# A change to a kernel

A Trainium2 kernel in raw Bass. Each change is traced through the code before it is run; then its result is given, and at the end why.

## The inputs

From the reference program:

~~~python
D_MODEL = 1024
BATCH = 1
SEQ = 512
DEPTH = 1
CONV_WIDTH = 512
CONV_KERNEL = 31
N_HEADS = 8
QK_NOPE_DIM = 64
QK_ROPE_DIM = 32
V_HEAD_DIM = 64
Q_LORA_RANK = 384
KV_LORA_RANK = 256
ROPE_THETA = 10000.0
Q_BLOCK = 128
QK_HEAD_DIM = QK_NOPE_DIM + QK_ROPE_DIM
MLA_WIDTH = N_HEADS * V_HEAD_DIM
D_FF = 2816
FFN_KERNEL = 3
N_BRANCHES = 2
NORM_EPS = 1e-6
IN_SPLITS = (2 * CONV_WIDTH, Q_LORA_RANK, KV_LORA_RANK, QK_ROPE_DIM, N_BRANCHES * D_MODEL)
D_IN = 2 * CONV_WIDTH + Q_LORA_RANK + KV_LORA_RANK + QK_ROPE_DIM + N_BRANCHES * D_MODEL
ATT_HEADS = 8
ATT_HEAD_DIM = 128
KV_LATENT = 256
IDX_HEADS = 8
IDX_DIM = 64
TOPK_MAX = 256
ATT_SCALE = ATT_HEAD_DIM ** -0.5
INDEX_SCALE = (IDX_HEADS ** -0.5) * (IDX_DIM ** -0.5)
DN_HEADS = 8
DN_DK = 128
DN_DV = 128
CONV_WIDTH_2 = 4
CHUNK = 64
N_GROUPS = 4
EXPERTS_PER_GROUP = 8
N_EXPERTS = N_GROUPS * EXPERTS_PER_GROUP
EXPERT_TOPK = 2
EXPERT_FF = 512
MOE_BLOCK = 128
LN_EPS = 1e-5
RMS_EPS = 1e-6
N_IN = sum(COL_SIZES)
def setup_inputs(seed=0):
    out = dict(first_inputs(seed))
    for name, value in second_inputs(seed + 1).items():
        if name != "x":
            out[name + "_2"] = value
    return out
def setup_inputs(seed=0):
    import zlib
    import numpy as np
    out = dict(_drawn_inputs(seed))
    spreads = {}
    factors = {'norm1_g': 4.662,
     'conv_dw_b': 3.056,
     'conv_ln_g': 4.217,
     'conv_ln_b': 4.872,
     'b_conv_out': 3.364,
     'q_norm_g': 8.0,
     'kv_norm_g': 8.0,
     'norm2_g': 3.224,
     'ffn_dw_b': 3.06,
     'b_ada_2': 3.941,
     'kv_norm_g_2': 8.0,
     'dn_norm_g_2': 26.552}
    for name, (base, spread) in spreads.items():
        noise = np.random.default_rng([zlib.crc32(name.encode()), seed]).standard_normal(out[name].shape)
        drawn = base * np.exp(spread * noise) if base else spread * noise
        out[name] = jnp.asarray(drawn.astype(out[name].dtype))
    for name, factor in factors.items():
        out[name] = (out[name] * factor).astype(out[name].dtype)
    return out
~~~

## The kernel

This version passes the check below. Parts that the changes do not touch are left out, as marked.

~~~python
from contextlib import ExitStack
import numpy as np
import concourse.bass as bass
from concourse import mybir
ACT = mybir.ActivationFunctionType
ALU = mybir.AluOpType
AX = mybir.AxisListType
F32 = mybir.dt.float32
I32 = mybir.dt.int32
BF16 = mybir.dt.bfloat16
U32 = mybir.dt.uint32
P = 128
S = 512
TT = S // P
D = 1024
DT = D // P
# ... lines 17 to 26 left out
BANKS = 8
# ... lines 28 to 32 left out
SECOND_SUMS = 4
EARLY_MOD = 2
class Plan:
    def __init__(self):
# ... lines 37 to 41 left out
        self.holder = [None] * BANKS
        self.claimed = [0] * BANKS
# ... lines 44 to 46 left out
        self.rotation(range(BANKS))
# ... lines 48 to 58 left out
    def rotation(self, plain, pairs=()):
        self.plain = sorted(plain, key=lambda b: self.claimed[b])
        self.twins = sorted(pairs, key=lambda b: self.claimed[b])
# ... lines 62 to 67 left out
    def pair(self, first, second, blocks, between=lambda: None):
        self.align(CHUNK)
        at = self.weights(blocks[0] + blocks[1])
        bank = self.twins[0]
        self.twins = self.twins[1:] + [bank]
        for j, (name, i, engine) in enumerate((first, second)):
            self.pair_of[name, i] = len(self.pair_at)
            self.job(name, i, engine, shared=(at, CHUNK), bank=bank + j)
            if j == 0:
                between()
        self.pair_at.append(at)
    def job(self, name, i, engine, blocks=None, shared=None, bank=None):
        if bank is None:
            bank = self.plain[0]
            self.plain = self.plain[1:] + [bank]
        self.claim(name, i, bank)
        n = len(self.jobs)
        self.jobs.append((name, i, engine))
        self.number[name, i] = n
        self.count[engine] += 1
        self.emptied[name, i] = (engine, self.count[engine])
        if blocks is not None:
            at, many = self.weights(blocks), len(blocks)
        elif shared is not None:
            at, many = shared
        else:
            return
        self.first[name, i] = at
        for c in range(at // CHUNK, (at + many - 1) // CHUNK + 1):
            self.last_user[c] = n
def column_blocks(weight, rows, cols):
    return [(weight, k, cols) for k in range(rows // P)]
def span(a, n=P):
    return ("cols", a, n)
# ... lines 102 to 108 left out
def plan_first(p):
# ... lines 110 to 112 left out
    for t in range(CT):
        p.job("cgate", t, "act", column_blocks("w_in", D, span(CW + t * P)))
        p.job("cval", t, "dve", column_blocks("w_in", D, span(t * P)))
    for t in range(QR // P):
        p.job("qc", t, "act", column_blocks("w_in", D, span(2 * CW + t * P)))
    for t in range(KVR // P):
        p.job("kvc", t, "act", column_blocks("w_in", D, span(2 * CW + QR + t * P)))
    p.job("ssq", 0, "act")
    p.job("kr", 0, "dve", column_blocks("w_in", D, ("rope", None, kr)))
    p.job("sskv", 0, "act")
    for h in range(H1):
        base = h * (NOPE + ROPE)
        p.job("uq", h, "dve", column_blocks("w_uq", QR, ("rope", base, base + NOPE)))
    for i in range(H1 // 2):
        p.job("uk", i, "act", column_blocks("w_ukv", KVR, ("pair", 2 * i * P, (2 * i + 1) * P)))
# ... lines 128 to 141 left out
    for t in range(DT):
        p.job("g1", t, "act", column_blocks("w_in", D, span(g0 + t * P)))
        p.job("g2", t, "act", column_blocks("w_in", D, span(g0 + D + t * P)))
        p.job("mo", t, "dve", column_blocks("w_mla_out", H1 * VD, span(t * P)))
# ... lines 146 to 149 left out
    for t in range(DT):
        p.job("co", t, "dve", column_blocks("w_conv_out", CW, span(t * P)))
    for t in range(DT):
        p.job("wo", t, "dve", column_blocks("w_out", D, span(t * P)))
    p.job("ss2", 0, "act")
    p.job("fg", 0, "dve", column_blocks("w_ffn_up", D, span(0)))
    p.job("fu", 0, "dve", column_blocks("w_ffn_up", D, span(FF)))
    p.rotation((6, 7), (0, 2, 4))
    for t in range(1, FT):
        p.pair(("fg", t, "dve"), ("fu", t, "dve"),
               [column_blocks("w_ffn_up", D, span(at + t * P)) for at in (0, FF)])
    p.rotation(range(BANKS))
    for t in range(DT):
        p.job("fd", t, "dve", column_blocks("w_ffn_down", FF, span(t * P)))
    p.job("ssf", 0, "act")
def block_array(inputs, block):
# ... lines 166 to 168 left out
    name, k, cols = block
    w = inputs[name]
    w = w.reshape(-1, w.shape[-1])[k * P:(k + 1) * P]
    kind = cols[0]
    if kind == "cols":
        c = w[:, cols[1]:cols[1] + cols[2]]
        out[:, :c.shape[1]] = c
    elif kind == "rope":
        if cols[1] is not None:
            out[:, :NOPE] = w[:, cols[1]:cols[1] + NOPE]
        r, h = cols[2], ROPE // 2
# ... lines 180 to 182 left out
    elif kind == "pair":
        out[:, :64] = w[:, cols[1]:cols[1] + 64]
        out[:, 64:] = w[:, cols[2]:cols[2] + 64]
    elif kind == "head":
        out[:, :w.shape[1]] = w
    elif kind == "small":
        for j, at in enumerate((C_WI, C_A, C_B)):
            out[:, 8 * j:8 * j + 8] = w[:, at:at + 8]
    elif kind == "v":
        for j in range(2):
            h = 2 * cols[1] + j
# ... lines 194 to 225 left out
def vec_array(inputs):
    out = np.zeros((P, NVEC), np.float32)
    def put(name, a):
        at, n = VECS[name]
        out[:, at:at + n] = a
    def flat(name):
        return inputs[name].reshape(inputs[name].shape[-1])
    for name, n in (("norm1_g", 8), ("conv_dw_b", CT), ("conv_ln_g", CT), ("conv_ln_b", CT),
# ... lines 234 to 236 left out
        put(name, columns(flat(name), n))
    put("conv_dw_w", inputs["conv_dw_w"][0].reshape(CK, CT, P).transpose(2, 1, 0).reshape(P, -1))
    put("ffn_dw_w", inputs["ffn_dw_w"][0].reshape(3, 2 * FT, P).transpose(2, 1, 0).reshape(P, -1))
    put("conv_w_2", inputs["conv_w_2"][0].reshape(4, 24, P).transpose(2, 1, 0).reshape(P, -1))
    put("ln_g_2", columns(inputs["ln_g_2"][0, 0], 8))
    put("ln_b_2", columns(inputs["ln_b_2"][0, 0], 8))
    j = np.arange(P) % (ROPE // 2)
    freq = 1.0 / (np.float32(10000.0) ** (np.arange(0, ROPE, 2, dtype=np.float32) / ROPE))
    put("freq", freq.astype(np.float32)[j][:, None])
    row = np.arange(P)
    turn = np.where(row < 96, 0.25, np.where(row < 112, 0.5, 0.0))
    put("phase", (turn * TWO_PI).astype(np.float32)[:, None])
    put("turn", turn.astype(np.float32)[:, None])
    return out
class Core:
    def __init__(self, nc, ctx, plan, args):
# ... lines 253 to 255 left out
        self.ps = ctx.enter_context(nc.psum_tensor("banks", [P, BANKS, 512], F32))
        self.ring = self.sb("ring", [P, 4 * PART * P])
        self.ident = self.sb("ident", [P, P])
        self.ones = self.sb("ones", [P, P])
# ... lines 260 to 266 left out
        rows = nc.dram_tensor("expert_rows", [NB * SLOTS, D], F32, kind="Internal").ap()
# ... lines 268 to 276 left out
    def sem(self, name):
        if name not in self.sems:
            self.sems[name] = self.ctx.enter_context(self.nc.semaphore(name))
        return self.sems[name]
# ... lines 281 to 283 left out
    def view(self, at, *shape):
        n = int(np.prod(shape))
        assert at + n <= ARENA, (at, n)
        v = self.arena[:, at:at + n]
        if len(shape) == 2:
            return v.rearrange("p (a b) -> p a b", a=shape[0])
        if len(shape) == 3:
            return v.rearrange("p (a b c) -> p a b c", a=shape[0], b=shape[1])
        return v
    def bank(self, name, i):
        return self.ps[:, self.plan.banks[name, i], :]
    def reused(self, name, i):
        return self.plan.held[name, i] is not None
    def bank_free(self, name, i):
        return self.put_away(*self.plan.held[name, i])
# ... lines 299 to 315 left out
    def mixed(self, at=None):
        v = self.ring[:, 3 * PART * P:4 * PART * P] if at is None else self.arena[:, at:at + PART * P]
        return v.rearrange("p (j k s) -> p j k s", j=4, k=4)
# ... lines 319 to 323 left out
X_, H_, BIG_ = 0, 4096, 8192
# ... lines 325 to 344 left out
def weight_sums(c, v, n):
    at = c.plan.pair_at[n]
    w11, w12, w21, w22 = (c.weight(at + 4 * j, 4) for j in range(4))
    s1, s2, s4 = (c.summed(n, j) for j in range(3))
    v.wait_ge(*c.landed(at))
    if n >= 2:
        v.wait_ge(c.sem("pair_second"), n - 1)
    v.tensor_tensor(s1, w21, w22, ALU.add)
    v.drain()
    v.tensor_tensor(s2, s1, w11, ALU.subtract)
    v.tensor_tensor(w21, w11, w21, ALU.subtract)
    v.drain()
    v.tensor_tensor(s4, w12, s2, ALU.subtract).then_inc(c.sem("weight_sums"), 1)
def moving_sums(c, v, rows, mixed):
    b11, b12, b21, b22 = (rows[:, 4 * k:4 * k + 4, s * HALF_S:(s + 1) * HALF_S] for k in range(2) for s in range(2))
    t1, t2, t3, t4 = (mixed[:, j] for j in range(4))
# ... lines 361 to 366 left out
class Halves:
    def __init__(self, c, first, second, rows, mixed, sums):
        self.c, self.first, self.second = c, first, second
        self.n = c.plan.pair_of[first]
        self.at = c.plan.pair_at[self.n]
        self.rows, self.mixed, self.sums = rows, mixed, sums
        a, b = c.bank(*first), c.bank(*second)
        self.c11, self.c12 = a[:, 0:HALF_S], a[:, HALF_S:S]
        self.c21, self.c22 = b[:, 0:HALF_S], b[:, HALF_S:S]
# ... lines 376 to 380 left out
def pair_opens(c, pe, h, fresh):
    for name, i in (h.first, h.second):
        if c.reused(name, i):
            pe.wait_ge(*c.bank_free(name, i))
    if fresh:
        half = c.ones[:, :].bitcast(BF16)
# ... lines 387 to 389 left out
    pe.wait_ge(c.sem("weight_sums"), h.n + 1)
    pe.wait_ge(c.sem("moving_sums"), h.sums + 1)
    pair_product(pe, h.c12, c.summed(h.n, 0), h.mixed[:, 0]).then_inc(c.sem("pair_opened"), 1)
def pair_second(c, pe, h):
    pe.wait_ge(c.sem("pair_seeded"), h.n + 1)
    pe.wait_ge(c.sem("moving_sums"), h.sums + 3)
    pair_product(pe, h.c22, c.summed(h.n, 1), h.mixed[:, 1])
    pair_product(pe, h.c11, c.weight(h.at + 4, 4), h.rows[:, 4:8, 0:HALF_S]).then_inc(c.sem("pair_second"), 1)
def pair_third(c, pe, h):
    pe.wait_ge(c.sem("pair_upper"), h.n + 1)
    pair_product(pe, h.c22, c.weight(h.at + 8, 4), h.mixed[:, 2]).then_inc(c.sem("pair_third"), 1)
    pair_product(pe, h.c12, c.summed(h.n, 2), h.rows[:, 4:8, HALF_S:S]).then_inc(c.sem("job_done"), 1)
def pair_closes(c, pe, h):
    pe.wait_ge(c.sem("pair_lower"), h.n + 1)
    pe.wait_ge(c.sem("moving_sums"), h.sums + 4)
    pair_product(pe, h.c21, c.weight(h.at + 12, 4), h.mixed[:, 3]).then_inc(c.sem("job_done"), 1)
def pairs_pe(c, pe, pairs, fresh=3, closed=lambda j: None):
    pair_opens(c, pe, pairs[0], fresh > 0)
    for j, h in enumerate(pairs):
        pair_second(c, pe, h)
        if j:
            pair_closes(c, pe, pairs[j - 1])
            closed(j - 1)
        if j + 1 < len(pairs):
            pair_opens(c, pe, pairs[j + 1], j + 1 < fresh)
        pair_third(c, pe, h)
    pair_closes(c, pe, pairs[-1])
    closed(len(pairs) - 1)
def up_pairs(c):
    return [Halves(c, ("fg", t), ("fu", t), c.view(H_, DT, S), c.mixed(), 0) for t in range(1, FT)]
def pair_seeds(c, a, h):
    a.wait_ge(c.sem("pair_opened"), h.n + 1)
    a.activation(h.c22, h.c11, ACT.Copy)
    a.activation(c.aside(h.n), h.c12, ACT.Copy).then_inc(c.sem("pair_seeded"), 1)
def pair_upper(c, v, h):
    v.wait_ge(c.sem("pair_second"), h.n + 1)
    v.tensor_tensor(h.c12, h.c22, c.aside(h.n), ALU.add).then_inc(c.sem("pair_upper"), 1)
def pair_lower(c, v, h):
    v.wait_ge(c.sem("pair_third"), h.n + 1)
    v.tensor_copy(h.c21, h.c22)
    v.tensor_tensor(h.c22, h.c22, c.aside(h.n), ALU.add).then_inc(c.sem("pair_lower"), 1)
def first_pe(c, pe):
    x, h = c.view(X_, DT, S), c.view(H_, DT, S)
# ... lines 433 to 439 left out
    squares = [0, 0]
    def gemm(name, i, rhs, tiles, ready=None, since=0):
        if c.reused(name, i):
            pe.wait_ge(*c.bank_free(name, i))
        bank, at = c.bank(name, i), c.plan.first[name, i]
# ... lines 445 to 451 left out
    def column_sum(name, k, tiles):
        if k == 0 and c.reused(name, 0):
            pe.wait_ge(*c.bank_free(name, 0))
        squares[0] += 1
        pe.wait_ge(c.sem("squares"), squares[0])
        m = pe.matmul(c.bank(name, 0), c.ones[:, :], sq[:, k % 4, :], start=k == 0, stop=k == tiles - 1)
# ... lines 458 to 481 left out
    for t in range(TT):
        pe.wait_ge(*c.bank_free("v", t))
        bank = c.bank("v", t)
# ... lines 485 to 492 left out
    for i in range(n + 2):
        if i < n:
            hd, t = i // TT, i % TT
            pe.wait_ge(*c.bank_free("sc", i))
# ... lines 497 to 501 left out
        if 1 <= i <= n:
            pe.wait_ge(*c.bank_free("pt", i - 1))
# ... lines 504 to 508 left out
        if i >= 2:
            j = i - 2
            hd = j // TT
            pe.wait_ge(*c.bank_free("pv", j))
# ... lines 513 to 518 left out
    for t in range(TT):
        pe.wait_ge(*c.bank_free("ot", t))
        bank = c.bank("ot", t)
# ... lines 522 to 525 left out
    for t in range(DT):
# ... lines 527 to 530 left out
        if t == MEAN_AT:
            pe.wait_ge(*c.bank_free("cmean", 0))
            bank = c.bank("cmean", 0)
            pe.wait_ge(c.sem("conv"), CT)
            for k in range(CT):
                m = pe.matmul(bank, c.ones[:, :], cv[:, k, :], start=k == 0, stop=k == CT - 1)
# ... lines 537 to 550 left out
    pairs_pe(c, pe, up_pairs(c))
# ... lines 552 to 557 left out
def first_act(c, a):
    x, h = c.view(X_, DT, S), c.view(H_, DT, S)
# ... lines 560 to 567 left out
    def squares(source, tiles, before=lambda k: None, tables=False):
        for k in range(tiles):
# ... lines 570 to 575 left out
            a.activation(sq[:, k % 4, :], source(k), ACT.Square).then_inc(c.sem("squares"), 1)
# ... lines 577 to 579 left out
        bank = c.bank(name, 0)
        a.activation(rstd if out is None else out, bank, ACT.Sqrt, bias=eps, scale=1.0 / width) \
# ... lines 582 to 585 left out
    squares(lambda k: x[:, k, :], DT)
# ... lines 587 to 593 left out
        bank = c.bank("cgate", t)
# ... lines 595 to 597 left out
    for t in range(3):
        a.wait_ge(*c.finished("qc", t))
        bank = c.bank("qc", t)
        a.activation(sq[:, t, :], bank, ACT.Square).then_inc(c.sem("squares"), 1)
# ... lines 602 to 606 left out
        bank = c.bank("kvc", t)
# ... lines 608 to 610 left out
    for t in range(2):
        a.activation(sq[:, t, :], kvc[:, t, :], ACT.Square).then_inc(c.sem("squares"), 1)
# ... lines 613 to 616 left out
        bank = c.bank("uq", i)
# ... lines 618 to 621 left out
        bank = c.bank("uk", i)
# ... lines 623 to 626 left out
        bank = c.bank("v", t)
# ... lines 628 to 650 left out
        bank = c.bank("ot", t)
        a.activation(oT[:, :, t * P:(t + 1) * P], bank.rearrange("p (j q) -> p j q", j=TT), ACT.Copy) \
            .then_inc(c.emptied("act", "ot", t), 1)
    for t in range(DT):
        a.wait_ge(*c.finished("g1", t))
        bank = c.bank("g1", t)
        a.activation(c.view(G1_, DT, S)[:, t, :], bank, ACT.Sigmoid).then_inc(c.emptied("act", "g1", t), 1)
        a.wait_ge(*c.finished("g2", t))
        bank = c.bank("g2", t)
# ... lines 660 to 662 left out
        if t == MEAN_AT:
# ... lines 664 to 666 left out
            squares(lambda k: cv[:, k, :], CT, lambda k: a.wait_ge(c.sem("centred"), k + 1))
# ... lines 668 to 675 left out
    squares(lambda k: x[:, k, :], DT, lambda k: a.wait_ge(*c.put_away("wo", k)), True)
# ... lines 677 to 692 left out
    pair_seeds(c, a, ups[0])
    middle_tap("fg", 0)
    for t in range(1, FT):
        middle_tap("fu", t - 1)
        gate_silu(t - 1)
        if t + 1 < FT:
            pair_seeds(c, a, ups[t])
# ... lines 700 to 702 left out
    squares(lambda k: x[:, k, :], DT, lambda k: a.wait_ge(*c.put_away("fd", k)), True)
    a.wait_ge(c.sem("h2"), 2 * DT)
    root("ssf", D)
def first_dve(c, v):
    x, h = c.view(X_, DT, S), c.view(H_, DT, S)
# ... lines 708 to 753 left out
        bank = c.bank("cval", t)
# ... lines 755 to 784 left out
    bank = c.bank("kr", 0)
# ... lines 786 to 794 left out
        bank = c.bank("uq", i)
# ... lines 796 to 829 left out
        bank = c.bank("mo", t)
# ... lines 831 to 846 left out
        bank = c.bank("co", t)
# ... lines 848 to 854 left out
    for t in range(DT):
        v.wait_ge(*c.finished("wo", t))
        bank = c.bank("wo", t)
# ... lines 858 to 863 left out
        if t >= 6:
            weight_sums(c, v, ups[t - 6].n)
# ... lines 866 to 871 left out
    moving_sums(c, v, h, c.mixed())
# ... lines 873 to 878 left out
        bank = c.bank(name, t)
# ... lines 880 to 896 left out
    for t in range(1, FT):
        pair_upper(c, v, ups[t - 1])
        outer_taps("fu", t - 1)
        gated(t - 1)
        pair_lower(c, v, ups[t - 1])
        outer_taps("fg", t)
        if t + 2 < FT:
            weight_sums(c, v, ups[t + 1].n)
# ... lines 905 to 908 left out
        bank = c.bank("fd", t)
# ... lines 910 to 932 left out
IH, ID = 8, 64
# ... lines 934 to 941 left out
ALPHA = 2.0 ** 0.25
LN_EPS = 1e-5
SET_ASIDE = -1e30
FUTURE = -1e38
TAKEN = -3e38
C_QA = 0
C_CK = C_QA + HA * AD
C_QI = C_CK + CKV
C_KI = C_QI + IH * ID
C_WI = C_KI + ID
C_DN = C_WI + IH
C_A = C_DN + 3 * D
# ... lines 954 to 959 stand in the diff
    return {10: (0, 2), 11: (4, 6), 12: (1, 3), 13: (5, 7)}.get(i, ())
def queries_at(i):
    return {13: (0, 2), 14: (4, 6), 16: (1, 3), 17: (5, 7)}.get(i, ())
MIXERS = {"z": ("act", "w_in_2", C_Z), "ga": ("act", "w_in_2", C_G), "gd": ("act", "w_in_2", C_G + D),
          "ba": ("dve", "w_br_att_2", 0), "bd": ("dve", "w_br_dn_2", 0)}
MIX_PAIRS = [(("z", 2 * i), ("z", 2 * i + 1)) for i in range(DH // 2)] \
    + [(("ga", i), ("gd", i)) for i in range(DT)] \
    + [((n, 2 * i), (n, 2 * i + 1)) for n in ("ba", "bd") for i in range(DT // 2)]
# ... lines 968 to 973 stand in the diff
               "ba": (yT, c.mixed(BA_), h_sums + 4), "bd": (q, c.mixed(), h_sums + 8)}
    return [Halves(c, a, b, *sources[a[0]]) for a, b in MIX_PAIRS]
def turns_x(i):
    return i % 4 == 2 and i < HA * TT
def place(b):
    return b // 2 + 4 * (b % 2)
def plan_second(p):
    w = "w_in_2"
    p.job("ki", 0, "act", column_blocks(w, D, ("pair", C_KI, C_KI)))
    p.job("qi", 0, "act", column_blocks(w, D, span(C_QI)))
    p.job("kb", 0, "dve", shared=(p.first["ki", 0], 2 * DT))
    for t in range(1, 4):
        p.job("qi", t, "act", column_blocks(w, D, span(C_QI + t * P)))
    p.align(8)
    small = p.weights(column_blocks(w, D, ("small",)))
    for t in range(TT):
        p.job("sm", t, "act", shared=(small, 8))
    for t in range(2):
        p.job("ck", t, "act", column_blocks(w, D, span(C_CK + t * P)))
# ... lines 993 to 995 left out
    for h in range(HA):
        p.job("qa", h, "act", column_blocks(w, D, span(C_QA + h * P)))
# ... lines 998 to 1001 left out
        v = p.weights([("w_uv_2", (4 * f + j) * 2 + k, ("head",)) for k in range(2) for j in range(4)])
        for t in range(TT):
            p.job("vh", f * TT + t, "act", shared=(v, 8))
    n = HA * TT
    for i in range(n + 2):
        if i < n:
            p.job("s2", i, "dve")
        if 1 <= i <= n:
            p.job("p2", i - 1, "act")
        if i >= 2:
            p.job("o2", i - 2, "dve")
            if (i - 2) % HA == HA - 1:
                for f in range(2):
# ... lines 1015 to 1023 stand in the diff
        for b in decays_at(i):
            p.job("gb", b, "act")
            p.job("kk", b, "dve")
        for b in queries_at(i):
            p.job("qk", b, "dve")
    def merge_32(pair):
        for b in pair:
            p.job("P0", b, "dve")
        for b in pair:
            p.job("vt", b, "dve")
    def merge_32_done(pair):
        for b in pair:
            p.job("Y0", b, "act")
# ... lines 1037 to 1046 left out
        pair, ahead = (2 * t, 2 * t + 1), (2 * t + 2, 2 * t + 3)
# ... lines 1048 to 1065 left out
    p.rotation((6, 7), (0, 2, 4))
    for j, ((a, i), (b, k)) in enumerate(MIX_PAIRS):
        p.pair((a, i, MIXERS[a][0]), (b, k, MIXERS[b][0]),
               [column_blocks(MIXERS[n][1], D, span(MIXERS[n][2] + t * P)) for n, t in ((a, i), (b, k))])
        for t in turns_o(j):
            p.job("oT", t, "dve")
    p.rotation(range(BANKS))
    p.align(CHUNK)
    wo = p.weights([("w_out_2", k, span(j * P)) for k in range(DT) for j in range(DT)])
# ... lines 1075 to 1093 left out
QE_, ST_, MSK_ = BA_ + 8192, BA_ + 9216, BA_ + 10240
# ... lines 1095 to 1102 left out
AG_, AB_ = H_ + 2 * D, H_ + 3 * D
LN_S, MV_S, ROOT_S, RSTD_S = 0, 48, 56, 60
(WI_S, ARAW_S, G_S, BETA_S, CUM_S, LAST_S, EG_S, ET_S, EL_S, KB_S, NALOG_S, DTB_S, TMP_S, TMP2_S) = \
    (32 * i for i in range(14))
M8_S, NM_S, RSUM_S, RINV_S = 448, 472, 476, 480
SQ_S, SK_S, RK_S, BK_S, BV_S, SO_S = WI_S, ARAW_S, TMP_S, TMP2_S, NALOG_S, DTB_S
SMALL = 578
KB2_S = 576
def squares_view(c, i):
    return c.view((W_ + 1024, W_ + 1536, QE_, QE_ + 512)[i % 4], S)
def decay_view(c, b):
    return c.view(V_ + 512 * place(b), S)
def tokens(small, at):
    return small[:, at:at + 32].rearrange("p (t h) -> p t h", t=TT)
def sums(c, pe, name, tiles, source, counted, squares, used=True):
    pe.wait_ge(*c.bank_free(name[0], name[1]))
    bank = c.bank(name[0], name[1])
    for k in range(tiles):
        squares[0] += 1
        pe.wait_ge(c.sem(counted), squares[0])
        m = pe.matmul(bank, c.ones[:, :], source(k), start=k == 0, stop=k == tiles - 1)
        m.then_inc(c.sem("job_done") if k == tiles - 1 else c.sem("squares2_used"), 1)
def second_pe(c, pe):
    x, h = c.view(X_, DT, S), c.view(H_, DT, S)
# ... lines 1127 to 1131 left out
    done = c.sem("job_done")
    squares = [0]
    def gemm(name, i, rhs, tiles, ready=None):
        if c.reused(name, i):
            pe.wait_ge(*c.bank_free(name, i))
        bank, at = c.bank(name, i), c.plan.first[name, i]
# ... lines 1138 to 1148 left out
    pe.wait_ge(*c.bank_free("kb", 0))
# ... lines 1150 to 1154 left out
    m.then_inc(done, 1)
    for t in range(1, 4):
        gemm("qi", t, lambda k: h[:, k, :], DT, ready="h" if t == 1 else None)
    for t in range(TT):
        pe.wait_ge(*c.bank_free("sm", t))
        bank = c.bank("sm", t)
# ... lines 1161 to 1164 left out
        m.then_inc(done, 1)
    for t in range(2):
        gemm("ck", t, lambda k: h[:, k, :], DT)
    sums(c, pe, ("ssck", 0), 2, lambda k: sq[:, k, :], "squares2", squares)
    pe.wait_ge(*c.put_away("ki", 0))
    for i in range(3 * IH):
        t, hd = 1 + i // IH, i % IH
        r = 64 * (hd % 2)
        pe.wait_ge(*c.bank_free("is", i))
        bank = c.bank("is", i)
        pe.wait_ge(*c.put_away("qi", hd // 2))
        pe.matmul(bank[:, 0:(t + 1) * P], qi[r:r + 64, hd // 2, t * P:(t + 1) * P], ki[r:r + 64, 0:(t + 1) * P],
                  start=True, stop=True).then_inc(done, 1)
# ... lines 1178 to 1182 left out
    for i in range(2 * TT):
        f, t = i // TT, i % TT
        pe.wait_ge(*c.bank_free("vh", i))
        bank = c.bank("vh", i)
# ... lines 1187 to 1190 left out
        m.then_inc(done, 1)
    n = HA * TT
    for i in range(n + 2):
        if i < n:
            t, hd = i // HA, i % HA
            pe.wait_ge(*c.bank_free("s2", i))
# ... lines 1197 to 1199 left out
            pe.matmul(bank[:, 0:(t + 1) * P], qa[:, hd, t * P:(t + 1) * P], kh[:, hd, 0:(t + 1) * P],
                      start=True, stop=True).then_inc(done, 1)
        if 1 <= i <= n:
            j = i - 1
            pe.wait_ge(*c.bank_free("p2", j))
# ... lines 1205 to 1208 left out
            m.then_inc(done, 1)
        if i >= 2:
            j = i - 2
            t, hd = j // HA, j % HA
            pe.wait_ge(*c.bank_free("o2", j))
# ... lines 1214 to 1219 left out
            m.then_inc(done, 1)
            if hd == HA - 1:
                for f in range(2):
                    pe.wait_ge(*c.bank_free("y2", 2 * t + f))
# ... lines 1224 to 1228 left out
                    m.then_inc(done, 1)
        if turns_x(i):
            j = i // 4
            pe.wait_ge(*c.bank_free("xt", j))
# ... lines 1233 to 1238 left out
            m.then_inc(done, 1)
    tri = c.view(MSK_, 9, P)[:, TRI, :]
    g = tokens(c.small, G_S)
# ... lines 1242 to 1244 left out
        return range(4 * (b % 2), 4 * (b % 2) + 4)
    def each(name, b, f):
        pe.wait_ge(*c.bank_free(name, b))
        bank = c.bank(name, b)
        for j, hd in enumerate(heads(b)):
            m = f(bank[:, j * P:(j + 1) * P], j, hd)
        m.then_inc(done, 1)
    def mm(out, lhsT, rhs, start=True, stop=True):
        return pe.matmul(out, lhsT, rhs, start=start, stop=stop)
    def ts(b):
        return slice(b // 2 * P, b // 2 * P + P)
    def pairs(at, b):
# ... lines 1257 to 1283 stand in the diff
            each("kk", b, lambda o, j, hd: mm(o, k_[:, hd, ts(b)], k_[:, hd, ts(b)]))
        for b in queries_at(i):
            pe.wait_ge(c.sem("qkv_silu"), 8 + 4 * (b % 2) + 4)
            each("qk", b, lambda o, j, hd: mm(o, k_[:, hd, ts(b)], q[:, hd, ts(b)]))
    def merge_32(pair):
        for b in pair:
            pe.wait_ge(c.sem("unit"), 2 * TT)
            pe.wait_ge(c.sem("expanded"), b + 1)
            each("P0", b, lambda o, j, hd: mm(o, solved(M_, b)[:, j, :], pairs(Y0_, b)[:, j, :]))
        for b in pair:
            pe.wait_ge(c.sem("qkv_silu"), 16 + 4 * (b % 2) + 4)
            each("vt", b, lambda o, j, hd: pe.transpose(o, v_[:, hd, ts(b)], c.ident[:, :]))
    def merge_32_done(pair):
# ... lines 1297 to 1312 left out
        pair, ahead = (2 * t, 2 * t + 1), (2 * t + 2, 2 * t + 3)
# ... lines 1314 to 1348 left out
    pairs_pe(c, pe, mix_pairs(c, SECOND_SUMS), closed=turn_o)
    pe.wait_ge(*c.put_away("bd", DT - 1))
    htok = c.view(HTOK_, TT, D)
    def out_gemm(i):
        t, f = i // 2, i % 2
        pe.wait_ge(*c.bank_free("wo2", i))
        bank, at = c.bank("wo2", i), c.plan.first["wo2", i]
# ... lines 1356 to 1360 left out
        m.then_inc(done, 1)
    def turn_h3(t):
        for f in range(2):
            pe.wait_ge(*c.bank_free("ht", 2 * t + f))
# ... lines 1365 to 1369 left out
            m.then_inc(done, 1)
    def router(t):
        pe.wait_ge(*c.bank_free("rt", t))
        bank, turned = c.bank("rt", t), h3_turned(c, t)
# ... lines 1374 to 1378 left out
        m.then_inc(done, 1)
# ... lines 1380 to 1391 left out
    pe.wait_ge(*c.bank_free("rank", 0))
# ... lines 1393 to 1395 left out
    for t in range(TT):
        m = pe.matmul(ranks[:, t + 1:, :], c.ones[:, :], sel[:, t:t + 1, :].to_broadcast([P, TT - t, NE]),
                      start=False, stop=t == TT - 1)
    m.then_inc(done, 1)
def h3_turned(c, t):
    return c.view(H_ + t % 2 * D, DT, P)
def second_act(c, a):
    x, h = c.view(X_, DT, S), c.view(H_, DT, S)
# ... lines 1404 to 1408 left out
    sm = c.small
    sem = c.sem
    def put(name, i, out, func=ACT.Copy, cols=512, **kw):
        a.wait_ge(*c.finished(name, i))
        bank = c.bank(name, i)
        a.activation(out, bank[:, 0:cols], func, **kw).then_inc(c.emptied("act", name, i), 1)
# ... lines 1415 to 1419 left out
    for j, (name, out) in enumerate((("ki", ki), ("qi", qi[:, 0, :]))):
        a.wait_ge(c.sem("raw_scaled"), j + 1)
        put(name, 0, out, ACT.Identity, bias=sm[:, KB2_S + j:KB2_S + j + 1])
    for t in range(1, 4):
        put("qi", t, qi[:, t, :])
    for t in range(TT):
        a.wait_ge(*c.finished("sm", t))
        bank = c.bank("sm", t)
        if t == 0:
            a.wait_ge(c.sem("mod_rows"), 16)
        a.activation(tokens(sm, WI_S)[:, t, :], bank[:, 0:8], ACT.Copy, scale=INDEX_SCALE)
        a.activation(tokens(sm, ARAW_S)[:, t, :], bank[:, 8:16], ACT.Copy)
        a.activation(tokens(sm, BETA_S)[:, t, :], bank[:, 16:24], ACT.Sigmoid).then_inc(c.emptied("act", "sm", t), 1)
    for t in range(2):
        a.wait_ge(*c.finished("ck", t))
        bank = c.bank("ck", t)
        a.activation(sq[:, t, :], bank, ACT.Square).then_inc(sem("squares2"), 1)
        a.activation(ck[:, t, :], bank, ACT.Copy).then_inc(c.emptied("act", "ck", t), 1)
    put("ssck", 0, rstd, ACT.Sqrt, bias=c.cons[:, 0:1], scale=1.0 / CKV)
    for i in range(3 * IH):
# ... lines 1440 to 1442 left out
        put("is", i, relu[:, i % 4, 0:w], ACT.Relu, w)
    for i in range(HA):
        put("qa", i, qa[:, i, :])
    tmp, nal = sm[:, TMP_S:TMP_S + 32], sm[:, NALOG_S:NALOG_S + 32]
    a.wait_ge(c.sem("powers"), 1)
    for i in range(HA):
        put("kh", i, kh[:, i, :])
# ... lines 1450 to 1456 left out
    for i in range(2 * TT):
        put("vh", i, vh[:, i % TT, 512 * (i // TT):512 * (i // TT) + 512])
    n = HA * TT
    staged = c.view(QI_, 2, D)
    for i in range(n + 2):
# ... lines 1462 to 1466 left out
        if i and turns_x(i - 1):
# ... lines 1468 to 1470 left out
            put("xt", j, staged[:, j // 2 % 2, j % 2 * 512:j % 2 * 512 + 512], scale=ALPHA)
        if 1 <= i <= n:
# ... lines 1473 to 1476 left out
            put("p2", j, probT[:, j % 2, 0:w], cols=w)
# ... lines 1478 to 1487 left out
    def decay_exps(b):
        upper, lower = c.view(QK_ + 512 * b, S), c.view(A5_ + 512 * (place(b) % 2), S)
        a.wait_ge(c.sem("decays"), place(b) + 1)
        put("gb", b, decay_view(c, b), ACT.Exp)
# ... lines 1492 to 1496 left out
        a.wait_ge(c.sem("unit"), place(b) + 1)
        for r in range(0, P, BLK):
            last = a.activation(out[r:r + BLK, 4 * b:4 * b + 4, :], m[r:r + BLK, :, r:r + BLK], ACT.Copy)
        last.then_inc(sem("compacted"), 1)
    def expand(b):
        a.wait_ge(c.sem("inverse"), 1)
        if b >= 2:
            a.wait_ge(*c.finished("X0", b - 2))
        for at, of in ((Y0_, YC_), (X0_, XC_)):
            out = c.view(at + 512 * (b % 2), 4, P)
            blocks = c.view(of, BLK, 32).rearrange("p s h -> p h s")
            for r in range(0, P, BLK):
# ... lines 1509 to 1515 stand in the diff
        if i == 8:
            for half in range(2):
                a.wait_ge(c.sem(f"x_spilled{half}"), 32)
        if i >= 16:
            a.wait_ge(c.sem("q_decayed"), i - 15)
        a.activation(qkv[:, t, :], bank, ACT.Copy, scale=c.vecs[:, w + 3:w + 4]).then_inc(sem("last_tap"), 1)
        a.wait_ge(*c.put_away("dc", t))
        a.activation(qkv[:, t, :], qkv[:, t, :], ACT.Silu).then_inc(sem("qkv_silu"), 1)
        if i < 16:
            a.drain()
            if i >= 4:
                a.wait_ge(*c.finished("l2", DC_ORDER[i - 4]))
# ... lines 1528 to 1539 stand in the diff
            a.activation(sm[:, ET_S:ET_S + 32], sm[:, ET_S:ET_S + 32], ACT.Exp).then_inc(sem("powers_back"), 1)
        if i == 15:
            a.wait_ge(c.sem("powers"), 3)
            a.activation(sm[:, BV_S:BV_S + 32], sm[:, RK_S:RK_S + 32], ACT.Sqrt).then_inc(sem("powers_back"), 1)
        for b in decays_at(i):
            decay_exps(b)
        for b in decays_at(i - 1):
            compact(b)
        if i in (21, 22):
            expand(i - 21)
    def merge_32_done(pair):
        for b in pair:
            put("Y0", b, pairs(Y1_, b))
    def merge_64(pair):
        for b in pair:
            put("Y1", b, pairs(Y1_, b))
# ... lines 1556 to 1560 left out
        pair, ahead = (2 * t, 2 * t + 1), (2 * t + 2, 2 * t + 3)
# ... lines 1562 to 1586 left out
    mixes = mix_pairs(c, SECOND_SUMS)
    outs = {"z": zt, "ga": c.view(V_, DT, S), "gd": c.view(BA_ + 4096, DT, S)}
    def activated(key):
        name, i = key
        if name in outs:
            put(name, i, outs[name][:, i, :], ACT.Silu if name == "z" else ACT.Sigmoid)
    pair_seeds(c, a, mixes[0])
    a.wait_ge(c.sem("powers"), 4)
    a.activation(sm[:, SO_S:SO_S + 32], sm[:, SO_S:SO_S + 32], ACT.Sqrt).then_inc(sem("powers_back"), 1)
    for j, h in enumerate(mixes):
        if j:
            activated(mixes[j - 1].second)
        if j + 1 < len(mixes):
            pair_seeds(c, a, mixes[j + 1])
# ... lines 1601 to 1606 left out
    def put_h3(i):
        put("ht", i, c.view(H_ + i // 2 % 2 * D + i % 2 * 512, 512))
    root(0)
    for t in range(1, TT):
        if t >= 2:
            put("rt", t - 2, logits[:, t - 2, :], cols=36)
# ... lines 1613 to 1615 left out
    put("rt", TT - 2, logits[:, TT - 2, :], cols=36)
    put_h3(2 * TT - 2)
    put_h3(2 * TT - 1)
    put("rt", TT - 1, logits[:, TT - 1, :], cols=36)
# ... lines 1620 to 1622 left out
def second_dve(c, v):
    x, h = c.view(X_, DT, S), c.view(H_, DT, S)
# ... lines 1625 to 1628 left out
    sm, sem = c.small, c.sem
    v.wait_ge(c.sem("h"), DT)
    moving_sums(c, v, h, c.mixed())
# ... lines 1632 to 1646 left out
    wi = tokens(sm, WI_S)
# ... lines 1648 to 1714 left out
    masks = c.view(MSK_, 9, P)
    rk, bk, bv = sm[:, RK_S:RK_S + 32], sm[:, BK_S:BK_S + 32], sm[:, BV_S:BV_S + 32]
    beta, power_q = sm[:, BETA_S:BETA_S + 32], sm[:, SQ_S:SQ_S + 32]
    cum, last = sm[:, CUM_S:CUM_S + 32], sm[:, LAST_S:LAST_S + 32]
    def per_head(table, b):
        g0 = 4 * (b % 2)
        return tokens(sm, table)[:, b // 2, g0:g0 + 4].unsqueeze(2).to_broadcast([P, 4, P])
# ... lines 1722 to 1731 left out
    def decays(b):
        v.wait_ge(*c.finished("gb", b))
        bank = c.bank("gb", b)
        upper, lower = c.view(QK_ + 512 * b, 4, P), pairs(A5_, place(b))
        v.tensor_tensor(upper, wide(bank), per_head(CUM_S, b), ALU.subtract)
# ... lines 1737 to 1743 left out
        bank = c.bank("kk", b)
# ... lines 1745 to 1751 left out
        bank = c.bank("qk", b)
# ... lines 1753 to 1763 left out
        v.drain()
        for r in range(BLK - 1):
            n, w = BLK - 1 - r, r + 1
            now = product[:, 0:n * w].rearrange("p (a b) -> p a b", a=n)
            rows = inv[:, r + 1:, 0:w]
            v.tensor_tensor(now, lower[:, r, r + 1:].unsqueeze(2).to_broadcast([P, n, w]),
                            inv[:, r, 0:w].unsqueeze(1).to_broadcast([P, n, w]), ALU.mult)
            v.drain()
            v.tensor_tensor(rows, rows, now, ALU.subtract)
            v.drain()
            yield
        v.transpose(c.view(YC_, BLK * BLK), c.view(XW_, BLK * BLK))
        v.transpose(c.view(XC_, BLK, BLK), inv.rearrange("p a b -> p b a")).then_inc(sem("inverse"), 1)
# ... lines 1777 to 1787 stand in the diff
        w = VECS["conv_w_2"][0] + 4 * t
        for s in (1, 2, 3):
            m = v.scalar_tensor_tensor(qkv[:, t, s:S], bank[:, 0:S - s], c.vecs[:, w + 3 - s:w + 4 - s],
                                       qkv[:, t, s:S], ALU.mult, ALU.add)
# ... lines 1792 to 1798 stand in the diff
            v.wait_ge(*c.put_away("l2", DC_ORDER[7]))
            v.tensor_scalar(rk, sm[:, SK_S:SK_S + 32], EPS, None, ALU.add)
            v.drain()
            v.reciprocal(rk, rk).then_inc(sem("powers"), 1)
            v.drain()
            v.tensor_tensor(bk, rk, beta, ALU.mult)
            v.drain()
        if i == 16:
            v.wait_ge(c.sem("powers_back"), 2)
            v.scalar_tensor_tensor(sm[:, KB_S:KB_S + 32], bk, -1.0, sm[:, EG_S:EG_S + 32], ALU.mult, ALU.mult)
            v.wait_ge(c.sem("powers_back"), 3)
            v.tensor_tensor(bv, bv, beta, ALU.mult)
            v.drain()
# ... lines 1812 to 1815 left out
        if i == 20:
            v.wait_ge(*c.put_away("l2", DC_ORDER[15]))
# ... lines 1818 to 1823 left out
    def mask(i):
        return masks[:, i, :].unsqueeze(1).to_broadcast([P, 4, P])
# ... lines 1826 to 1847 left out
    for t in range(TT):
        pair, ahead = (2 * t, 2 * t + 1), (2 * t + 2, 2 * t + 3)
# ... lines 1850 to 1865 left out
        for b in pair if t + 1 < TT else ():
            v.wait_ge(*c.finished("st", b))
            bank = c.bank("st", b)
            if t == 0:
                v.tensor_copy(st[:, 4 * (b % 2):4 * (b % 2) + 4, :], wide(bank)).then_inc(c.emptied("dve", "st", b), 1)
                continue
# ... lines 1872 to 1881 left out
    mixes = mix_pairs(c, SECOND_SUMS)
    weight_sums(c, v, mixes[0].n)
    weight_sums(c, v, mixes[1].n)
    v.wait_ge(*c.put_away("o", 2 * TT - 1))
    v.scalar_tensor_tensor(power, power, 1.0 / P, sm[:, SQ_S:SQ_S + 32], ALU.mult, ALU.add).then_inc(sem("powers"), 1)
# ... lines 1887 to 1910 left out
    for j, p in enumerate(mixes):
        pair_upper(c, v, p)
# ... lines 1913 to 1916 left out
        pair_lower(c, v, p)
        gated(p.first)
        if j + 2 < len(mixes):
            weight_sums(c, v, mixes[j + 2].n)
# ... lines 1921 to 1927 left out
        if j == MIXES_Y:
            v.drain()
            v.wait_ge(c.sem("y_back"), 16)
            moving_sums(c, v, c.view(K_, DT, S), c.mixed(BA_))
        if j == MIXES_O:
            v.drain()
            v.wait_ge(*c.finished("gd", DT - 1))
            moving_sums(c, v, q, c.mixed())
# ... lines 1936 to 1976 left out
def second_pool(c, g):
# ... lines 1978 to 2002 left out
    masks = c.view(MSK_, 9, P)
    g.memset(masks[:, MASK_32:TRI, :], -1.0)
    g.memset(masks[:, TRI:TRI_STRICT + 1, :], 1.0)
# ... lines 2006 to 2008 left out
    for i, b in ((MASK_32, 32), (MASK_64, 64)):
        m = masks[:, i, :].rearrange("p (n h j) -> p n h j", h=2, j=b)
# ... lines 2011 to 2020 left out
        g.affine_select(out=masks[:, i, :], in_=masks[:, i, :], compare_op=ALU.not_equal, fill=1.0, base=0,
                        pattern=[[-1, P]], channel_multiplier=1)
    g.affine_select(out=masks[:, TRI, :], in_=masks[:, TRI, :], compare_op=ALU.is_ge, fill=0.0, base=0,
                    pattern=[[1, P]], channel_multiplier=-1)
    g.affine_select(out=masks[:, TRI_STRICT, :], in_=masks[:, TRI_STRICT, :], compare_op=ALU.is_gt, fill=0.0, base=0,
# ... lines 2026 to 2028 left out
    g.memset(c.cons[:, 2:3], 0.0).then_inc(c.sem("masks"), 1)
# ... lines 2030 to 2115 left out
def route_dve(c, v):
# ... lines 2117 to 2165 left out
    bank = c.bank("rank", 0)
# ... lines 2167 to 2174 left out
    v.tensor_tensor_scan(end, c.ones[:, 0:NE], nb, 0.0, ALU.mult, ALU.add)
# ... lines 2176 to 2274 left out
def expert_place(c, n, part):
# ... lines 2276 to 2279 left out
    return c.view((X_, BA_ + 4096, K_, V_, H_)[i - 4], PART * P)
# ... lines 2281 to 2455 left out
        bank = c.ps[:, T_BANK + side, :].rearrange("p (k e s) -> p k e s", k=4, e=2)
# ... lines 2457 to 2482 left out
def experts_dve(c, v):
# ... lines 2484 to 2501 left out
    for n in range(NE):
# ... lines 2503 to 2511 left out
        elif n:
# ... lines 2513 to 2592 left out
Y0_ROWS, Y1_ROWS, Z_ = K_, H_, V_
# ... lines 2594 to 2640 left out
def constants_pool(c, g):
    g.memset(c.cons[:, 0:1], EPS)
    g.memset(c.view(U_, CT * (S + CK - 1)), 0.0).then_inc(c.sem("pads"), 1)
    g.memset(c.ones[:, :], 1.0).then_inc(c.sem("constants"), 1)
    g.drain()
    g.affine_select(out=c.ident[:, :], in_=c.ones[:, :], compare_op=ALU.is_equal, fill=0.0, base=0,
# ... lines 2647 to 2724 left out
~~~

## The check

Each version is built for the chip and then run in the instruction-level simulator with its race detector on. The run must end, and the outputs must be finite and agree with the reference within bounds. A version can fail by a data race, a semaphore race, a deadlock, NaN or inf, wrong values, a read of memory that it has not written, or a refusal by the build. The simulator fills memory that was never written with NaN and refuses most reads of bytes that still belong to an earlier tile.

## Change 1, to the kernel above

~~~diff
--- before.py
+++ after.py
@@ -954,6 +954,7 @@
 C_B = C_A + DH
 C_Z = C_B + DH
 C_G = C_Z + D
+DC_PAIRS = 5
 DC_ORDER = tuple(range(8, 16)) + tuple(range(8)) + tuple(range(16, 24))
 BLK = 32
 def decays_at(i):
@@ -968,6 +969,9 @@
 SCALES_O, TURNS_O, MIXES_Y, MIXES_O = range(0, 4), range(4, 8), 9, 13
 def turns_o(j):
     return (2 * (j - TURNS_O[0]), 2 * (j - TURNS_O[0]) + 1) if j in TURNS_O else ()
+def dc_pairs(c, h_sums):
+    return [Halves(c, ("dc", DC_ORDER[2 * j]), ("dc", DC_ORDER[2 * j + 1]), c.view(H_, DT, S), c.mixed(), h_sums)
+            for j in range(DC_PAIRS)]
 def mix_pairs(c, h_sums):
     h, yT, q = (c.view(at, DT, S) for at in (H_, K_, Q_))
     sources = {"z": (h, c.mixed(), h_sums), "ga": (h, c.mixed(), h_sums),
@@ -1015,9 +1019,22 @@
                     p.job("y2", (i - 2) // HA * 2 + f, "act")
         if turns_x(i):
             p.job("xt", i // 4, "act")
+    p.rotation((6, 7), (0, 2, 4))
     for i, t in enumerate(DC_ORDER):
-        p.job("dc", t, "dve", column_blocks(w, D, span(C_DN + t * P)))
-        if 2 <= i < 18:
+        if i < 2 * DC_PAIRS:
+            if i % 2 == 0:
+                u = DC_ORDER[i + 1]
+                p.pair(("dc", t, "dve"), ("dc", u, "dve"), [column_blocks(w, D, span(C_DN + n * P)) for n in (t, u)])
+                continue
+        else:
+            if i == 2 * DC_PAIRS:
+                p.rotation(range(BANKS))
+            p.job("dc", t, "dve", column_blocks(w, D, span(C_DN + t * P)))
+        if i % 2 and i < 2 * DC_PAIRS:
+            for n in (i - 3, i - 2):
+                if n >= 0:
+                    p.job("l2", DC_ORDER[n], "act")
+        elif 2 <= i < 18:
             p.job("l2", DC_ORDER[i - 2], "act")
         if i == 3:
             p.job("G", 0, "act")
@@ -1257,27 +1274,38 @@
         return c.view(at + 512 * (b % 2), 4, P)
     def solved(at, b):
         return c.view(at + 512 * b, 4, P)
+    def length(n):
+        u = DC_ORDER[n]
+        pe.wait_ge(*c.bank_free("l2", u))
+        bank = c.bank("l2", u)
+        squares[0] += 1
+        pe.wait_ge(c.sem("squares2"), squares[0])
+        for k in range(TT):
+            m = pe.matmul(bank[:, k:k + 1], squares_view(c, n)[:, k * P:(k + 1) * P], c.ones[:, 0:1],
+                          start=True, stop=True)
+        m.then_inc(done, 1)
+    def decay_sums():
+        pe.wait_ge(c.sem("masks"), 1)
+        pe.wait_ge(*c.bank_free("G", 0))
+        bank = c.bank("G", 0)
+        pe.wait_ge(c.sem("g"), 1)
+        for u in range(TT):
+            pe.matmul(bank[:, 8 * u:8 * u + 8], tri, g[:, u, :], start=True, stop=True)
+            m = pe.matmul(bank[:, 32 + 8 * u:40 + 8 * u], c.ones[:, :], g[:, u, :], start=True, stop=True)
+        m.then_inc(done, 1)
+    def lengths(j):
+        for n in (2 * j - 2, 2 * j - 1):
+            if n >= 0:
+                length(n)
+        if j == 1:
+            decay_sums()
+    pairs_pe(c, pe, dc_pairs(c, SECOND_SUMS), closed=lengths)
     for i, t in enumerate(DC_ORDER):
+        if i < 2 * DC_PAIRS:
+            continue
         gemm("dc", t, lambda k: h[:, k, :], DT)
-        if 2 <= i < 18:
-            u = DC_ORDER[i - 2]
-            pe.wait_ge(*c.bank_free("l2", u))
-            bank = c.bank("l2", u)
-            squares[0] += 1
-            pe.wait_ge(c.sem("squares2"), squares[0])
-            for k in range(TT):
-                m = pe.matmul(bank[:, k:k + 1], squares_view(c, i - 2)[:, k * P:(k + 1) * P], c.ones[:, 0:1],
-                              start=True, stop=True)
-            m.then_inc(done, 1)
-        if i == 3:
-            pe.wait_ge(c.sem("masks"), 1)
-            pe.wait_ge(*c.bank_free("G", 0))
-            bank = c.bank("G", 0)
-            pe.wait_ge(c.sem("g"), 1)
-            for u in range(TT):
-                pe.matmul(bank[:, 8 * u:8 * u + 8], tri, g[:, u, :], start=True, stop=True)
-                m = pe.matmul(bank[:, 32 + 8 * u:40 + 8 * u], c.ones[:, :], g[:, u, :], start=True, stop=True)
-            m.then_inc(done, 1)
+        if i < 18:
+            length(i - 2)
         for b in decays_at(i):
             each("gb", b, lambda o, j, hd: mm(o, g[:, b // 2, hd:hd + 1].to_broadcast([P, P]), tri))
             pe.wait_ge(c.sem("qkv_silu"), 8)
@@ -1509,7 +1537,13 @@
                 last = a.activation(out[r:r + BLK, :, r:r + BLK], blocks[r:r + BLK, 4 * b:4 * b + 4, :], ACT.Copy)
         last.then_inc(sem("expanded"), 1)
     a.wait_ge(*c.put_away("o2", n - 1))
+    opened = dc_pairs(c, SECOND_SUMS)
+    pair_seeds(c, a, opened[0])
+    def dc_length(u):
+        put("l2", u, tokens(sm, SQ_S if u < 8 else SK_S)[:, :, u % 8], cols=TT)
     for i, t in enumerate(DC_ORDER):
+        if i % 2 == 0 and i // 2 + 1 < DC_PAIRS:
+            pair_seeds(c, a, opened[i // 2 + 1])
         a.wait_ge(*c.finished("dc", t))
         bank = c.bank("dc", t)
         w = VECS["conv_w_2"][0] + 4 * t
@@ -1528,12 +1562,19 @@
             if i == 2:
                 a.wait_ge(c.sem("y_spilled"), 16)
             a.activation(squares_view(c, i), qkv[:, t, :], ACT.Square).then_inc(sem("squares2"), 1)
-        if 2 <= i < 18:
-            u = DC_ORDER[i - 2]
-            put("l2", u, tokens(sm, SQ_S if u < 8 else SK_S)[:, :, u % 8], cols=TT)
-        if i == 3:
+        if i < 2 * DC_PAIRS:
+            if i % 2 == 0:
+                for n in (i - 4, i - 3):
+                    if n >= 0:
+                        dc_length(DC_ORDER[n])
+        elif i == 2 * DC_PAIRS:
+            for n in (i - 4, i - 3, i - 2):
+                dc_length(DC_ORDER[n])
+        elif i < 18:
+            dc_length(DC_ORDER[i - 2])
+        if i == 4:
             put("G", 0, sm[:, CUM_S:CUM_S + 64], cols=64)
-        if i == 5:
+        if i == 6:
             a.wait_ge(c.sem("powers"), 2)
             a.activation(sm[:, EG_S:EG_S + 32], sm[:, CUM_S:CUM_S + 32], ACT.Exp)
             a.activation(sm[:, EL_S:EL_S + 32], sm[:, LAST_S:LAST_S + 32], ACT.Exp)
@@ -1777,11 +1818,17 @@
     v.wait_ge(c.sem("masks"), 1)
     v.wait_ge(*c.finished("xt", 2 * TT - 1))
     steps = block_inverses()
+    weight_sums(c, v, dc_pairs(c, SECOND_SUMS)[0].n)
+    weight_sums(c, v, dc_pairs(c, SECOND_SUMS)[1].n)
+    pair_upper(c, v, dc_pairs(c, SECOND_SUMS)[0])
+    halves = dc_pairs(c, SECOND_SUMS)
     for i, t in enumerate(DC_ORDER):
         for b in decays_at(i - 1)[1:]:
             key_products(b)
         for b in queries_at(i - 1):
             query_products(b)
+        if i % 2 == 0 and i < 2 * DC_PAIRS:
+            pair_lower(c, v, halves[i // 2])
         v.wait_ge(*c.finished("dc", t))
         bank = c.bank("dc", t)
         v.wait_ge(c.sem("last_tap"), i + 1)
@@ -1792,7 +1839,11 @@
             if s < 3:
                 v.drain()
         m.then_inc(c.emptied("dve", "dc", t), 1)
-        if i == 4:
+        if i % 2 == 0 and i // 2 + 2 < DC_PAIRS:
+            weight_sums(c, v, halves[i // 2 + 2].n)
+        if i % 2 == 0 and i // 2 + 1 < DC_PAIRS:
+            pair_upper(c, v, halves[i // 2 + 1])
+        if i == 5:
             v.wait_ge(*c.put_away("G", 0))
             v.tensor_tensor(sm[:, ET_S:ET_S + 32], last, cum, ALU.subtract).then_inc(sem("powers"), 1)
         if i == 10:
~~~

### Trace

**Step 1. The hunks in order.**
- `DC_PAIRS = 5`: a constant.
- `dc_pairs`: five `Halves` over `DC_ORDER[0..9]`, with rows `H_`, `c.mixed()` and the sums base.
- Plan: `p.rotation((6, 7), (0, 2, 4))`; dc jobs 0..9 become pairs; `l2` jobs are queued two at a time on odd i; the full rotation returns at i == 10.
- PE: `length`, `decay_sums` and `lengths` are new; `pairs_pe(..., closed=lengths)` runs before the loop, and the loop now starts at i = 10.
- ACT: `pair_seeds` is added; the `l2` puts move to even i; `G` moves from 3 to 4 and the `EG` powers from 5 to 6.
- DVE: `weight_sums`, `pair_upper` and `pair_lower` are added; the `ET` subtraction moves from 4 to 5.

**Step 2. Do the pair counters continue correctly?**
`pair_of` takes `len(self.pair_at)`. The up pairs use `range(1, FT)`, with FT = 2816/128 = 22, so n = 0..20. The dc pairs are then n = 21..25 and the mixes start at 26. Each pair semaphore waits for `h.n + 1` and gets one increment per pair, in the same order on every engine. The DVE's early `weight_sums` for n = 21 and 22 wait for `pair_second` at 20 and 21, which the 21 up pairs supply. This closes.

**Step 3. Moving operand.**
`moving_sums(c, v, h, c.mixed())` stands at the start of `second_dve`, the first set after four earlier increments, and `SECOND_SUMS` is 4. The z pairs read the same `h` and `c.mixed()` later, so both are already kept through the dc phase. The places of `c.summed` and `c.aside` are in left-out lines, so whether they overlap anything live here cannot be read.

**Step 4. Does PE finish jobs in plan order?**
Write pair k's jobs as ka and kb. The plan gives 0a, 0b, 1a, 1b, then at i = 3 `l2` 0, `l2` 1 and `G`, then 2a, 2b, `l2` 2, `l2` 3, and so on. In `pairs_pe` the `job_done` increments are:
- third(0): 0a
- closes(0): 0b, then lengths(0), which does nothing
- third(1): 1a
- closes(1): 1b, then lengths(1): `l2` 0, `l2` 1, `G`
- third(2): 2a
- closes(4): 4b, then lengths(4): `l2` 6 and 7

The orders agree. ACT empties in the order `l2` 0, 1, `G`, 2, 3, ..., with 6, 7 and 8 at i = 10. That matches the plan as well.

**Step 5. Start of the pipeline, i = 0.**
PE opens pair 0. ACT seeds it, and PE runs second(0). The DVE's early `pair_upper` follows. PE opens pair 1, whose weight sums were also made early, and third(0) gives 0a.

ACT at i = 0 first seeds pair 1, then takes 0a. The DVE does `pair_lower(0)`, the taps, `weight_sums` of pair 2, and `pair_upper(1)`. That last one waits for second(1), which needs the seed of pair 1. No cycle appears at this trip.

**Step 6. i = 1 and i = 2.**
PE's closes(0) has `pair_lower` from the DVE. It opens pair 2, and third(1) has `pair_upper(1)`. ACT at i = 2 seeds pair 2 and takes 1a. The DVE at i = 2 runs `pair_lower(1)`, the taps, `weight_sums` of pair 3, and `pair_upper(2)`. PE runs second(2), then closes(1), which gives 1b, and calls `closed(1)`.

A sums slot that `weight_sums` of n overwrites belongs to n-2 or to an earlier pair. The DVE has already passed `finished("dc", t)` for that pair's first job, and that increment sits on the last product reading s4. This closes without a race.

**Step 7. Which banks do `l2` 0, `l2` 1 and `G` get?**
During the pairs, `self.plain` holds only banks 6 and 7. `job` takes `self.plain[0]` and moves it to the end. Call the first bank A and the other B. `l2` 0 takes A, `l2` 1 takes B, and `G` takes A again. The pairs take from `self.twins`, so they do not turn this list.

`G` therefore follows `l2` 0 in A. `bank_free("G", 0)` is `put_away(*held)`, the put-away of `l2` 0. The body of `claim` is left out, but `holder` per bank and the use of `held` in `bank_free` say this. Before the change the rotation spanned eight banks, so the two jobs were far apart.

**Step 8. When does ACT empty `l2` 0?**
For i < 10 the puts run only at even i, over `(i - 4, i - 3)`:
- i = 0: (-4, -3), none
- i = 2: (-2, -1), none
- i = 3: odd, none
- i = 4: (0, 1), the first put of `l2` 0

The top of i = 4 has `pair_seeds(c, a, opened[i // 2 + 1])`, which is pair 3, since 4 // 2 + 1 = 3 < 5. It waits for `pair_opened` at 25. ACT executes in order, as the Trainium skill's page on the PSUM buffer says of its strict FIFO queue, so the `l2` 0 put cannot pass that wait.

**Step 9. Can PE open pair 3 first?**
At j = 2, `pairs_pe` issues `pair_second(2)`, `pair_closes(1)` and `closed(1)`, and only then `pair_opens(pairs[3])` and `pair_third(2)`. `lengths(1)` runs `length(0)`, `length(1)` and `decay_sums()`. The last contains `pe.wait_ge(*c.bank_free("G", 0))`, which by step 7 waits for ACT's put of `l2` 0.

PE thus waits for ACT to pass i = 4, while ACT at i = 4 waits for a `pair_opened` that PE issues after that wait. Even without the seed, `a.wait_ge(*c.finished("dc", t))` at i = 4 needs 2a, from `pair_third(2)`, which also lies after `decay_sums`. The cycle closes twice.

**Step 10. Could another engine break the cycle?**
The wanted increment is ACT's emptied count for `l2` 0, attached only to the `put` in `dc_length`. The DVE meanwhile can do i = 3, then stops at `pair_lower(2)`, waiting for `pair_third(2)`. Nothing else adds to `pair_opened`. The halt does not depend on timing.

**Step 11. Remaining places.**
`length(0)` and `length(1)` need squares 0 and 1, made by ACT at i = 0 and 1, so PE does reach the `G` wait. The powers order on the DVE (5) and ACT (6) follows `G` at 4 and would hold. After i = 10 the eight-bank rotation is back. The first three pairs get `fresh`, one per twin bank.

**Step 12. Weighing.**
The certain fault is the three-way reuse of two plain banks: PE at `G`, ACT at the seed of pair 3. An overlap of `c.summed` or `c.aside` with live arena data would be met earlier, but no printed line shows one. The forecast is a deadlock in the dc phase of the second block.

Verdict before the run: it deadlocks (chance of passing: 4 in 100).

### Result

The version deadlocked.

~~~text
DeadlockException: Deadlock detected!
simulate(): machine quiescent with 15 timeline(s) still parked — deadlock:
  Core 0: PE waits for ACT, ACT waits for PE.
  The program has branches, so an instruction said to be still to come may never run.
  Core 0: PE is stuck at I-3329 (EventSemaphore, just before kernel.py:1293): emptied_act (Sem109) is 200 and must be >= 201. 
~~~

## Trying a fix

Steps 7 to 9 found this fault. The message shows PE waiting for `emptied_act` (Sem109), 200 against 201, before line 1293, the first matmul of `decay_sums`. Count 201 is the `put` of `l2` 0; the lines for ACT's own wait are cut off. The puts must join the odd trips, where the plan queues them.

~~~diff
--- before.py
+++ after.py
@@ -1564,11 +1564,8 @@
             a.activation(squares_view(c, i), qkv[:, t, :], ACT.Square).then_inc(sem("squares2"), 1)
         if i < 2 * DC_PAIRS:
-            if i % 2 == 0:
-                for n in (i - 4, i - 3):
+            if i % 2:
+                for n in (i - 3, i - 2):
                     if n >= 0:
                         dc_length(DC_ORDER[n])
-        elif i == 2 * DC_PAIRS:
-            for n in (i - 4, i - 3, i - 2):
-                dc_length(DC_ORDER[n])
         elif i < 18:
             dc_length(DC_ORDER[i - 2])
~~~

At i = 3 ACT needs only `pair_closes(1)` and two lengths, all ahead of PE's `G` wait, so bank A is emptied before ACT reaches the seed of pair 3. Trips 5, 7 and 9 follow `lengths(2)` to `lengths(4)` likewise, and the put order stays that of the plan. The remaining risk is a later fault that the halt hid: the places of `c.summed` and `c.aside`, or the shifted bank rotation. Passing is more likely than not. Chance of passing: 74 in 100.

The patched version passed the check.

The run confirms that the puts on odd trips cure the deadlock; the patched version was not run on a chip. The next seed now follows those puts. "The puts must join the odd trips" is too strong: by the printed order, puts before the seed in even trips would do. "ACT needs only" is false: i = 3 also waits on the DVE's `put_away("dc", t)`.

## Why change 1 failed

The deciding rule comes from the code: a wait must not precede, on its queue, what its producer needs. Before the change, `l2` 0 was put at i = 2 and the rotation had eight banks, which kept `G` away from it.

A chip should hang too: the Trainium skill's hang page lists unsatisfiable semaphore waits as a cause.

The trace in hindsight. The forecast of a deadlock in the dc phase was right, and for the right cause. Steps 7 to 9 decided it, and they hold.

Step 7 and the reading of count 201 as `l2` 0 rested on left-out lines, the body of `claim` among them; the message agrees with both. Step 6's claim that the sums slot "belongs to n-2" rested on the left-out `c.summed`. Step 3's doubt about overlaps of `c.summed` and `c.aside` is not settled by the deadlock itself; the patched version, which keeps those calls, shows that the simulator accepted them.

To carry over. When a change narrows a bank rotation or moves the instructions that empty its banks, list each job's previous bank holder and check that the engine emptying it does so before any wait on work the producer issues after its own bank wait.
